# A change to a kernel

A Trainium2 kernel in Tile. Each change is traced through the code before it is run; then its result is given, and at the end why.

## The inputs

From the reference program:

~~~python
D_MODEL = 1024
BATCH = 1
SEQ = 512
DEPTH = 1
DEC_BATCH = 1
DEC_SEQ = 32
PAST_LEN = 256
CHUNK = 64
N_META = 16
D_FF = 2816
D_CONV = 1024
CONV_WIDTH = 3
N_HEADS = 16
QK_NOPE = 64
QK_ROPE = 32
QK_DIM = QK_NOPE + QK_ROPE
V_HEAD = 64
Q_LORA = 384
KV_LORA = 128
ROPE_THETA = 10000.0
RMS_EPS = 1e-6
Q_BLOCK = 128
NEG_INF = -1e30
COL_SIZES = (D_CONV, D_CONV, D_CONV, Q_LORA, KV_LORA, QK_ROPE, D_MODEL, D_MODEL)
D_IN_ALL = sum(COL_SIZES)
kernel_name = "hybrid_shortconv_mla_macaron_stream_step"
_drawn_inputs = setup_inputs
def setup_inputs(seed: int = 0) -> dict:
    key = jax.random.key(seed)
    ks = jax.random.split(key, 32)
    f32 = jnp.float32
    def nrm(k, shape, scale):
        return jax.random.normal(k, shape, f32) * scale
    def gain(k, dim):
        return 1.0 + 0.02 * jax.random.normal(k, (DEPTH, dim), f32)
    return {
        "x_prompt": nrm(ks[0], (BATCH, SEQ, D_MODEL), 1.0),
        "x_sample": nrm(ks[1], (DEC_BATCH, DEC_SEQ, D_MODEL), 1.0),
        "cache_conv": nrm(ks[2], (DEPTH, DEC_BATCH, CONV_WIDTH - 1, D_CONV), 1.0),
        "cache_kv_latent": nrm(ks[3], (DEPTH, DEC_BATCH, PAST_LEN, KV_LORA), 1.0),
        "cache_k_rope": nrm(ks[4], (DEPTH, DEC_BATCH, PAST_LEN, QK_ROPE), 1.0),
        "meta_tokens": nrm(ks[5], (N_META, D_MODEL), 1.0),
        "ffn1_norm": gain(ks[6], D_MODEL),
        "ffn1_w_gate": nrm(ks[7], (DEPTH, D_MODEL, D_FF), D_MODEL ** -0.5),
        "ffn1_w_up": nrm(ks[8], (DEPTH, D_MODEL, D_FF), D_MODEL ** -0.5),
        "ffn1_w_down": nrm(ks[9], (DEPTH, D_FF, D_MODEL), D_FF ** -0.5),
        "mix_norm": gain(ks[10], D_MODEL),
        "w_in_all": nrm(ks[11], (DEPTH, D_MODEL, D_IN_ALL), D_MODEL ** -0.5),
        "conv_w": nrm(ks[12], (DEPTH, CONV_WIDTH, D_CONV), CONV_WIDTH ** -0.5),
        "w_conv_out": nrm(ks[13], (DEPTH, D_CONV, D_MODEL), D_CONV ** -0.5),
        "q_a_norm": gain(ks[14], Q_LORA),
        "w_uq": nrm(ks[15], (DEPTH, Q_LORA, N_HEADS * QK_DIM), Q_LORA ** -0.5),
        "kv_a_norm": gain(ks[16], KV_LORA),
        "w_ukv": nrm(ks[17], (DEPTH, KV_LORA, N_HEADS * (QK_NOPE + V_HEAD)), KV_LORA ** -0.5),
        "q_norm": gain(ks[18], QK_DIM),
        "k_norm": gain(ks[19], QK_DIM),
        "w_mla_out": nrm(ks[20], (DEPTH, N_HEADS * V_HEAD, D_MODEL), (N_HEADS * V_HEAD) ** -0.5),
        "w_out_all": nrm(ks[21], (DEPTH, D_MODEL, D_MODEL), D_MODEL ** -0.5),
        "ffn2_norm": gain(ks[22], D_MODEL),
        "ffn2_w_gate": nrm(ks[23], (DEPTH, D_MODEL, D_FF), D_MODEL ** -0.5),
        "ffn2_w_up": nrm(ks[24], (DEPTH, D_MODEL, D_FF), D_MODEL ** -0.5),
        "ffn2_w_down": nrm(ks[25], (DEPTH, D_FF, D_MODEL), D_FF ** -0.5),
    }
def setup_inputs(seed=0):
    import zlib
    import numpy as np
    out = dict(_drawn_inputs(seed))
    spreads = {}
    factors = {'ffn1_norm': 4.803,
     'q_a_norm': 8.0,
     'kv_a_norm': 2.746,
     'q_norm': 8.0,
     'k_norm': 8.0,
     'ffn2_norm': 7.95,
     'cache_conv': 3.876}
    for name, (base, spread) in spreads.items():
        noise = np.random.default_rng([zlib.crc32(name.encode()), seed]).standard_normal(out[name].shape)
        drawn = base * np.exp(spread * noise) if base else spread * noise
        out[name] = __import__('jax').numpy.asarray(drawn.astype(out[name].dtype))
    for name, factor in factors.items():
        out[name] = (out[name] * factor).astype(out[name].dtype)
    return out
~~~

## The kernel

This version passes the check below.

~~~python
from contextlib import ExitStack
import numpy as np
import concourse.bacc as bacc
import concourse.bass as bass
import concourse.tile as tile
from concourse import mybir
from concourse._compat import with_exitstack
from concourse.bass_utils import run_bass_kernel_spmd
from concourse.masks import make_identity
F32 = mybir.dt.float32
F32R = mybir.dt.float32r
I32 = mybir.dt.int32
AF = mybir.ActivationFunctionType
ALU = mybir.AluOpType
AX = mybir.AxisListType
PSUM = bass.MemoryType.PSUM
DRAM = bass.MemoryType.DRAM
P = 128
D = 1024
KD = D // P
META, SAMP, SEQ, PAST = 16, 32, 512, 256
MS = META + SAMP
T = MS + SEQ
L = SAMP + SEQ
FF = 2816
NF = FF // P
HEADS, NOPE, ROPE, QK, VD = 16, 64, 32, 96, 64
HALF = ROPE // 2
QLORA, KVL = 384, 128
KQ = QLORA // P
EPS = 1e-6
CHUNK = 64
NQ = SEQ // P
G = 4
NG = HEADS // G
OB, OC, OV = 0, D, 2 * D
OQ = 3 * D
OKV = OQ + QLORA
OGC = OKV + KVL + ROPE
OGM = OGC + D
KEYS = PAST + SAMP + META + SEQ
KP = PAST + SAMP
QP = 96
QW = QP + SAMP + SEQ
NEG = -1e30
WMAX = 1152
@with_exitstack
def encoder_step(ctx: ExitStack, tc: tile.TileContext, i, o, dbg=None):
    nc = tc.nc
    V, S, PE, GP = nc.vector, nc.scalar, nc.tensor, nc.gpsimd
    def dma(out, in_):
        return nc.sync.dma_start(out, in_)
    def f(ap):
        return ap.bitcast(F32)
    gp = ctx.enter_context(tc.tile_pool(name="glob", bufs=1))
    wp = ctx.enter_context(tc.tile_pool(name="wts", bufs=3))
    dp = ctx.enter_context(tc.tile_pool(name="spill", bufs=1, space=DRAM))
    ident = gp.tile([P, P], F32, tag="ident", name="ident")
    make_identity(nc, ident)
    ones = gp.tile([P, 1], F32, tag="ones", name="ones")
    GP.memset(ones, 1.0)
    cT = gp.tile([P, 72], F32, tag="cT", name="cT")
    gkv = gp.tile([P, KVL], F32, tag="gkv", name="gkv")
    cs = gp.tile([P, 5, 2, HALF], F32, tag="cs", name="cs")
    xh = gp.tile([P, KD, T], F32R, tag="xh", name="xh")
    xl = gp.tile([P, KD, T], F32R, tag="xl", name="xl")
    r1 = gp.tile([P, 5], F32, tag="r1", name="r1")
    r2 = gp.tile([P, 5], F32, tag="r2", name="r2")
    r3 = gp.tile([P, 5], F32, tag="r3", name="r3")
    gqk = gp.tile([P, 2], F32, tag="gqk", name="gqk")
    y_dram = dp.tile([KD, P, T], F32, tag="y_dram", name="y_dram")
    cy_dram = dp.tile([KD, P, L], F32, tag="cy_dram", name="cy_dram")
    at_dram = dp.tile([KD, P, L], F32, tag="at_dram", name="at_dram")
    G1, GM, G2, GQA, CW, CC = 0, 8, 16, 24, 27, 51
    def split(hi, lo, src):
        S.copy(hi, src)
        V.tensor_sub(lo, src, f(hi))
    def wblock(srcs):
        raw = wp.tile([P, WMAX], F32, tag="wr", name="wr")
        hi = wp.tile([P, WMAX], F32R, tag="wh", name="wh")
        lo = wp.tile([P, WMAX], F32R, tag="wl", name="wl")
        pos = 0
        views = []
        for src in srcs:
            k, c = src.shape[0] // P, src.shape[1]
            dma(
                raw[:, pos : pos + k * c].rearrange("p (k c) -> p k c", c=c),
                src.rearrange("(k p) c -> p k c", p=P),
            )
            views.append(
                tuple(
                    t[:, pos : pos + k * c].rearrange("p (k c) -> p k c", c=c)
                    for t in (hi, lo)
                )
            )
            pos += k * c
        split(hi[:, :pos], lo[:, :pos], raw[:, :pos])
        return views
    def mm3(out, a, b, start, stop):
        PE.matmul(out, a[0], b[0], start=start, stop=False)
        PE.matmul(out, a[0], b[1], start=False, stop=False)
        PE.matmul(out, a[1], b[0], start=False, stop=stop)
    def rsqrt(pool, out, v, n, tag):
        sh = list(v.shape)
        a = pool.tile(sh, F32, tag=tag + "a", name=tag + "a")
        b = pool.tile(sh, F32, tag=tag + "b", name=tag + "b")
        V.tensor_scalar(
            out.bitcast(I32), v.bitcast(I32), -0.5, 1597463007.0, op0=ALU.mult, op1=ALU.add
        )
        for _ in range(3):
            V.tensor_mul(a, out, out)
            V.scalar_tensor_tensor(b, a, -0.5, v, op0=ALU.mult, op1=ALU.mult)
            V.scalar_tensor_tensor(out, b, 1.5, out, op0=ALU.add, op1=ALU.mult)
    def spread(psum, rstd, R, n_ms, meta_first):
        for t in range(5):
            ps = psum.tile([P, 512], F32, tag="acc", name="spread")
            n = P if t < 4 else n_ms
            PE.matmul(
                ps[:, :n],
                rstd[:n, t : t + 1].to_broadcast([n, P]),
                ident[:n, :n],
                start=True,
                stop=True,
            )
            if t < 4:
                V.tensor_copy(R[:, MS + t * P : MS + (t + 1) * P], ps[:, :P])
            elif meta_first:
                V.tensor_copy(R[:, :MS], ps[:, :MS])
            else:
                V.tensor_copy(R[:, META:MS], ps[:, :SAMP])
                if n_ms > SAMP:
                    V.tensor_copy(R[:, :META], ps[:, SAMP:MS])
    def halves(ap, lo=0):
        n = (T - lo) // 2
        return ap[:, lo:].rearrange("p (h n) -> p h n", n=n)
    def ffn(pool, psum, wg, wu, wd, lo, y, R, chunks, done):
        n = (T - lo) // 2
        Rv = halves(R, lo)
        cols = [slice(lo + j * n, lo + (j + 1) * n) for j in range(2)]
        f0 = 0
        for c, nf in enumerate(chunks):
            ah = pool.tile([P, max(chunks), T], F32R, tag="ah", name="ah")
            al = pool.tile([P, max(chunks), T], F32R, tag="al", name="al")
            for j in range(nf):
                fc = slice((f0 + j) * P, (f0 + j + 1) * P)
                acc = []
                for w in (wg, wu):
                    ((wh, wl),) = wblock([w[:, fc]])
                    ps = psum.tile([P, 2, 512], F32, tag="acc", name="gu")
                    for k in range(KD):
                        for q in range(2):
                            mm3(
                                ps[:, q, :n],
                                (wh[:, k], wl[:, k]),
                                (xh[:, k, cols[q]], xl[:, k, cols[q]]),
                                k == 0,
                                k == KD - 1,
                            )
                    acc.append(ps)
                tg = pool.tile([P, 2, n], F32, tag="tg", name="tg", bufs=2)
                V.tensor_mul(tg, acc[0][:, :, :n], Rv)
                sg = pool.tile([P, 2, n], F32, tag="sg", name="sg", bufs=2)
                S.activation(sg, tg, AF.Silu)
                tu = pool.tile([P, 2, n], F32, tag="tu", name="tu", bufs=2)
                V.tensor_mul(tu, acc[1][:, :, :n], Rv)
                V.tensor_mul(tu, tu, sg)
                S.copy(halves(ah[:, j], lo), tu)
                V.tensor_sub(halves(al[:, j], lo), tu, f(halves(ah[:, j], lo)))
            for m in range(KD):
                ((wh, wl),) = wblock([wd[f0 * P : (f0 + nf) * P, m * P : (m + 1) * P]])
                ps = psum.tile([P, 2, 512], F32, tag="acc", name="dn")
                for j in range(nf):
                    for q in range(2):
                        mm3(
                            ps[:, q, :n],
                            (wh[:, j], wl[:, j]),
                            (ah[:, j, cols[q]], al[:, j, cols[q]]),
                            j == 0,
                            j == nf - 1,
                        )
                V.scalar_tensor_tensor(
                    halves(y[:, m], lo), ps[:, :, :n], 0.5, halves(y[:, m], lo),
                    op0=ALU.mult, op1=ALU.add,
                )
                if c == len(chunks) - 1:
                    done(m)
            f0 += nf
    def gained(m, ysrc, gain, lo, sq, tmp):
        g = cT[:, gain + m : gain + m + 1]
        S.activation(xh[:, m, lo:], ysrc, AF.Identity, scale=g)
        V.scalar_tensor_tensor(
            xl[:, m, lo:], ysrc, g, f(xh[:, m, lo:]), op0=ALU.mult, op1=ALU.subtract
        )
        if m == 0:
            GP.tensor_mul(sq[:, lo:], ysrc, ysrc)
        else:
            GP.tensor_mul(tmp[:, lo:], ysrc, ysrc)
            GP.tensor_add(sq[:, lo:], sq[:, lo:], tmp[:, lo:])
    def norm_stats(pool, psum, sq, rstd, meta):
        ps = psum.tile([P, 2, 512], F32, tag="acc", name="stat")[:, 0]
        ms = pool.tile([P, 5], F32, tag="ms", name="ms")
        V.memset(ms, 1.0)
        for t in range(4):
            PE.matmul(
                ps[:, t : t + 1], sq[:, MS + t * P : MS + (t + 1) * P], ones,
                start=True, stop=True,
            )
        if meta:
            sqm = pool.tile([P, MS], F32, tag="sqm", name="sqm")
            GP.tensor_copy(sqm[:, :SAMP], sq[:, META:MS])
            GP.tensor_copy(sqm[:, SAMP:], sq[:, :META])
            PE.matmul(ps[:MS, 4:5], sqm, ones, start=True, stop=True)
        else:
            PE.matmul(ps[:SAMP, 4:5], sq[:, META:MS], ones, start=True, stop=True)
        V.tensor_scalar(ms[:, :4], ps[:, :4], 1.0 / D, EPS, op0=ALU.mult, op1=ALU.add)
        n = MS if meta else SAMP
        V.tensor_scalar(ms[:n, 4:5], ps[:n, 4:5], 1.0 / D, EPS, op0=ALU.mult, op1=ALU.add)
        rsqrt(pool, rstd, ms, 5, "nr")
    def spread2(psum, rstd, R, n=MS):
        for t in range(5):
            if t % 2 == 0:
                ps = psum.tile([P, 2, 512], F32, tag="acc", name="spread")
            m = P if t < 4 else n
            PE.matmul(
                ps[:, t % 2, :m], rstd[:m, t : t + 1].to_broadcast([m, P]), ident[:m, :m],
                start=True, stop=True,
            )
            if t < 4:
                V.tensor_copy(R[:, MS + t * P : MS + (t + 1) * P], ps[:, t % 2, :P])
            else:
                V.tensor_copy(R[:, META:MS], ps[:, t % 2, :SAMP])
                if n > SAMP:
                    V.tensor_copy(R[:, :META], ps[:, t % 2, SAMP:MS])
    kvt = gp.tile([P, 5, KVL + ROPE], F32, tag="kvt", name="kvt")
    R1 = gp.tile([P, T], F32, tag="R", name="R1", bufs=2)
    with ExitStack() as es:
        pool = es.enter_context(tc.tile_pool(name="ffn1", bufs=1))
        y = pool.tile([P, KD, T], F32, tag="y", name="y")
        R2 = gp.tile([P, T], F32, tag="R", name="R2", bufs=2)
        yms = pool.tile([P, KD, MS], F32, tag="yms", name="yms")
        sq = pool.tile([P, T], F32, tag="sq", name="sq")
        tmp = pool.tile([P, T], F32, tag="sqt", name="sqt")
        with tc.tile_pool(name="ps0", bufs=8, space=PSUM) as psum:
            xp = pool.tile([P, 4, D], F32, tag="ah", name="xp")
            xm = pool.tile([P, D], F32, tag="al", name="xm")
            craw = pool.tile([P, P], F32, tag="craw", name="craw")
            for s, n, r in (
                (i["ffn1_norm"], 8, G1), (i["mix_norm"], 8, GM), (i["ffn2_norm"], 8, G2),
                (i["q_a_norm"], 3, GQA),
            ):
                dma(craw[r : r + n], s.rearrange("o (k p) -> (o k) p", p=P))
            dma(craw[CW : CW + 24], i["conv_w"].rearrange("o j (k p) -> (o j k) p", p=P))
            dma(craw[CC : CC + 16], i["cache_conv"].rearrange("o b j (k p) -> (o b j k) p", p=P))
            dma(xm[:META], i["meta_tokens"])
            dma(xm[META:MS], i["x_sample"][0])
            for t in range(4):
                dma(xp[:, t], i["x_prompt"][0, t * P : (t + 1) * P])
            qkr = pool.tile([2, QK], F32, tag="qkr", name="qkr")
            dma(qkr[0:1], i["q_norm"])
            dma(qkr[1:2], i["k_norm"])
            dma(gkv, i["kv_a_norm"].to_broadcast([P, KVL]))
            dma(cs, i["c_rope"])
            ps = psum.tile([P, 512], F32, tag="acc", name="pc")
            PE.transpose(ps[:, : CC + 16], craw[: CC + 16], ident[: CC + 16, : CC + 16])
            V.tensor_copy(cT[:, : CC + 16], ps[:, : CC + 16])
            ps = psum.tile([P, 512], F32, tag="acc", name="pc")
            PE.transpose(ps[:QK, :2], qkr, ident[:2, :2])
            V.tensor_copy(gqk[:QK], ps[:QK, :2])
            ss = pool.tile([P, 5], F32, tag="ss", name="ss")
            V.memset(ss, 1.0)
            for q in range(2):
                c0, c1 = ((0, 304), (304, 560))[q]
                for k in range(KD):
                    ps = psum.tile([P, 512], F32, tag="acc", name="px")
                    kc = slice(k * P, (k + 1) * P)
                    if q == 0:
                        PE.transpose(ps[:, :MS], xm[:MS, kc], ident[:MS, :MS])
                    for j in range(2):
                        t = 2 * q + j
                        off = MS + t * P - c0
                        PE.transpose(ps[:, off : off + P], xp[:, t, kc], ident)
                    src = ps[:, : c1 - c0]
                    g = cT[:, G1 + k : G1 + k + 1]
                    S.activation(xh[:, k, c0:c1], src, AF.Identity, scale=g)
                    V.scalar_tensor_tensor(
                        xl[:, k, c0:c1], src, g, f(xh[:, k, c0:c1]),
                        op0=ALU.mult, op1=ALU.subtract,
                    )
                    V.tensor_copy(y[:, k, c0:c1], src)
            for t in range(5):
                junk = pool.tile([P, D], F32, tag="junk", name="junk")
                src = xp[:, t] if t < 4 else xm[:MS]
                n = P if t < 4 else MS
                S.activation(junk[:n], src, AF.Square, accum_out=ss[:n, t : t + 1])
            ms = pool.tile([P, 5], F32, tag="ms", name="ms")
            V.tensor_scalar(ms, ss, 1.0 / D, EPS, op0=ALU.mult, op1=ALU.add)
            rsqrt(pool, r1, ms, 5, "nr")
            spread(psum, r1, R1, MS, True)
        with tc.tile_pool(name="ps1", bufs=4, space=PSUM) as psum:
            def done(m):
                dma(y_dram[m], y[:, m])
                V.tensor_copy(yms[:, m, :SAMP], y[:, m, META:MS])
                V.tensor_copy(yms[:, m, SAMP:], y[:, m, :META])
                gained(m, y[:, m], GM, 0, sq, tmp)
            ffn(
                pool, psum, i["ffn1_w_gate"][0], i["ffn1_w_up"][0], i["ffn1_w_down"][0],
                0, y, R1, (8, 8, 6), done,
            )
            norm_stats(pool, psum, sq, r2, True)
            wkv = pool.tile([P, KD, KVL + ROPE], F32, tag="wkv", name="wkv")
            dma(wkv, i["w_in_all"][0, :, OKV:OGC].rearrange("(k p) c -> p k c", p=P))
            for k in range(KD):
                V.tensor_scalar_mul(wkv[:, k], wkv[:, k], cT[:, GM + k : GM + k + 1])
            V.memset(kvt[:, 4], 0.0)
            for t in range(5):
                if t % 2 == 0:
                    ps = psum.tile([P, 2, 512], F32, tag="acc", name="kv")
                n = P if t < 4 else MS
                out = ps[:n, t % 2, : KVL + ROPE]
                for k in range(KD):
                    lhs = y[:, k, MS + t * P : MS + (t + 1) * P] if t < 4 else yms[:, k]
                    PE.matmul(out, lhs, wkv[:, k], start=k == 0, stop=k == KD - 1)
                S.copy(kvt[:n, t], out)
            spread2(psum, r2, R2)
    with ExitStack() as es:
        pool = es.enter_context(tc.tile_pool(name="mix", bufs=1))
        psum = es.enter_context(tc.tile_pool(name="ps2", bufs=3, space=PSUM))
        def acc():
            return psum.tile([P, 512], F32, tag="acc", name="acc")
        def tps():
            return psum.tile([P, 512], F32, tag="t", name="t")
        RR = pool.tile([P, T], F32, tag="RR", name="RR")
        GP.tensor_mul(RR, R2, R2)
        sqw = pool.tile([P, 7 * G * NOPE], F32, tag="sqw", name="sqw", bufs=1)
        kpe = pool.tile([P, 7, ROPE], F32, tag="kpe", name="kpe")
        pc = pool.tile([P, 2, KVL], F32, tag="pc", name="pc")
        dma(pc, i["cache_kv_latent"][0, 0].rearrange("(t p) c -> p t c", p=P))
        dma(kpe[:, 5:7], i["cache_k_rope"][0, 0].rearrange("(t p) c -> p t c", p=P))
        V.tensor_mul(kvt, kvt, r2[:, :, None].to_broadcast([P, 5, KVL + ROPE]))
        kv = kvt[:, :, :KVL]
        sqk = sqw[:, : 5 * KVL].rearrange("p (t c) -> p t c", c=KVL)
        V.tensor_mul(sqk, kv, kv)
        sk = pool.tile([P, 5], F32, tag="sk", name="sk")
        rk5 = pool.tile([P, 5], F32, tag="rk5", name="rk5")
        V.reduce_sum(sk, sqk, axis=AX.X)
        V.tensor_scalar(sk, sk, 1.0 / KVL, EPS, op0=ALU.mult, op1=ALU.add)
        rsqrt(pool, rk5, sk, 5, "kr")
        V.tensor_mul(kv, kv, rk5[:, :, None].to_broadcast([P, 5, KVL]))
        V.tensor_mul(kv, kv, gkv[:, None, :].to_broadcast([P, 5, KVL]))
        dma(o[3][0, 0, META:].rearrange("(t p) c -> p t c", p=P), kvt[:, :4, :KVL])
        dma(o[3][0, 0, :META], kvt[SAMP:MS, 4, :KVL])
        dma(o[6][0, 0], kvt[:SAMP, 4, :KVL])
        def rope(x1, x2, cos, sin, y1, y2, shape):
            n = int(np.prod(shape[1:]))
            tmp = []
            for j, (a, b) in enumerate(((x1, cos), (x2, sin), (x2, cos), (x1, sin))):
                t = pool.tile([P, 5 * G * HALF], F32, tag=f"rt{j}", name="rt")
                t = t[:, :n]
                if len(shape) == 4:
                    t = t.rearrange("p (a b c) -> p a b c", b=shape[2], c=shape[3])
                else:
                    t = t.rearrange("p (a c) -> p a c", c=shape[2])
                GP.tensor_mul(t, a, b)
                tmp.append(t)
            GP.tensor_sub(y1, tmp[0], tmp[1])
            GP.tensor_add(y2, tmp[2], tmp[3])
        rope(
            kvt[:, :, KVL : KVL + HALF], kvt[:, :, KVL + HALF :], cs[:, :, 0], cs[:, :, 1],
            kpe[:, :5, :HALF], kpe[:, :5, HALF:], [P, 5, HALF],
        )
        dma(o[4][0, 0, META:].rearrange("(t p) c -> p t c", p=P), kpe[:, :4])
        dma(o[4][0, 0, :META], kpe[SAMP:MS, 4])
        dma(o[7][0, 0], kpe[:SAMP, 4])
        ssr = pool.tile([P, 7], F32, tag="ssr", name="ssr")
        sqr = pool.tile([P, 7, ROPE], F32, tag="sqr", name="sqr")
        V.tensor_mul(sqr, kpe, kpe)
        V.reduce_sum(ssr, sqr, axis=AX.X)
        kvh = pool.tile([P, 7 * P], F32R, tag="kvh", name="kvh")
        kvl = pool.tile([P, 7 * P], F32R, tag="kvl", name="kvl")
        V.memset(f(kvh[:, 512:640]), 0.0)
        V.memset(f(kvl[:, 512:640]), 0.0)
        ps = tps()
        for t in range(4):
            PE.transpose(ps[:, t * P : (t + 1) * P], kvt[:, t, :KVL], ident)
        split(kvh[:, :512], kvl[:, :512], ps)
        ps = tps()
        PE.transpose(ps[:, :MS], kvt[:MS, 4, :KVL], ident[:MS, :MS])
        for t in range(2):
            PE.transpose(ps[:, P + t * P : P + (t + 1) * P], pc[:, t], ident)
        split(kvh[:, 512 : 512 + MS], kvl[:, 512 : 512 + MS], ps[:, :MS])
        split(kvh[:, 640:896], kvl[:, 640:896], ps[:, P : 3 * P])
        qh = pool.tile([P, KQ, L], F32R, tag="qh", name="qh")
        ql = pool.tile([P, KQ, L], F32R, tag="ql", name="ql")
        sqq = pool.tile([P, L], F32, tag="sqq", name="sqq")
        NL = L // 2
        for m in range(KQ):
            ((wh, wl),) = wblock([i["w_in_all"][0, :, OQ + m * P : OQ + (m + 1) * P]])
            g = cT[:, GQA + m : GQA + m + 1]
            for q in range(2):
                ps = acc()[:, :NL]
                c = slice(q * NL, (q + 1) * NL)
                x = slice(META + q * NL, META + (q + 1) * NL)
                for k in range(KD):
                    mm3(ps, (wh[:, k], wl[:, k]), (xh[:, k, x], xl[:, k, x]), k == 0, k == KD - 1)
                S.activation(qh[:, m, c], ps, AF.Identity, scale=g)
                V.scalar_tensor_tensor(
                    ql[:, m, c], ps, g, f(qh[:, m, c]), op0=ALU.mult, op1=ALU.subtract
                )
                if m == 0:
                    S.activation(sqq[:, c], ps, AF.Square)
                else:
                    S.activation(sqw[:, c], ps, AF.Square)
                    GP.tensor_add(sqq[:, c], sqq[:, c], sqw[:, c])
        ps = tps()
        for t in range(4):
            PE.matmul(
                ps[:, t : t + 1], sqq[:, SAMP + t * P : SAMP + (t + 1) * P], ones,
                start=True, stop=True,
            )
        PE.matmul(ps[:SAMP, 4:5], sqq[:, :SAMP], ones, start=True, stop=True)
        mq = pool.tile([P, 5], F32, tag="mq", name="mq")
        rq = pool.tile([P, 5], F32, tag="rq", name="rq")
        rq2 = pool.tile([P, 5], F32, tag="rq2", name="rq2")
        V.memset(mq, 1.0)
        V.scalar_tensor_tensor(
            mq[:, :4], ps[:, :4], 1.0 / QLORA, r2[:, :4], op0=ALU.mult, op1=ALU.mult
        )
        V.scalar_tensor_tensor(
            mq[:SAMP, 4:5], ps[:SAMP, 4:5], 1.0 / QLORA, r2[:SAMP, 4:5],
            op0=ALU.mult, op1=ALU.mult,
        )
        V.tensor_mul(mq, mq, r2)
        V.tensor_scalar_add(mq, mq, EPS)
        rsqrt(pool, rq, mq, 5, "kr")
        V.tensor_mul(rq, rq, r2)
        V.tensor_mul(rq2, rq, rq)
        gs = pool.tile([P, 1], F32, tag="gs", name="gs")
        V.scalar_tensor_tensor(
            gs[:QK], gqk[:QK, 0:1], QK ** -0.5, gqk[:QK, 1:2], op0=ALU.mult, op1=ALU.mult
        )
        KR = QK + 4
        kTh = pool.tile([P, KEYS], F32R, tag="kTh", name="kTh")
        kTl = pool.tile([P, KEYS], F32R, tag="kTl", name="kTl")
        qTh = pool.tile([P, QW], F32R, tag="qTh", name="qTh")
        qTl = pool.tile([P, QW], F32R, tag="qTl", name="qTl")
        cm = sqw[QK:KR, : KEYS + QW]
        dma(cm, i["c_mask"])
        S.copy(kTh[QK:KR], cm[:, :KEYS])
        S.copy(qTh[QK:KR], cm[:, KEYS:])
        V.memset(f(kTl[QK:KR]), 0.0)
        V.memset(f(qTl[QK:KR]), 0.0)
        V.memset(f(qTh[:QK, :QP]), 0.0)
        V.memset(f(qTl[:QK, :QP]), 0.0)
        NV = [META + (t + 1) * P for t in range(NQ)]
        PO = [sum(NV[:t]) + 32 * t for t in range(NQ)]
        pw = pool.tile([P, sum(NV) + 32 * NQ], F32, tag="pw", name="pw")
        for t in range(NQ):
            GP.memset(pw[:, PO[t] : PO[t] + 32], 0.0)
        NT = [512, 384, 256, 256]
        pTh = [pool.tile([P, n], F32R, tag=f"pTh{j}", name="pTh") for j, n in enumerate(NT)]
        pTl = [pool.tile([P, n], F32R, tag=f"pTl{j}", name="pTl") for j, n in enumerate(NT)]
        V.memset(f(pTh[3][:, :P]), 0.0)
        V.memset(f(pTl[3][:, :P]), 0.0)
        pMh = pool.tile([P, 512], F32R, tag="pMh", name="pMh")
        pMl = pool.tile([P, 512], F32R, tag="pMl", name="pMl")
        def expand(g):
            ((u0h, u0l),) = wblock([i["w_uq"][0, : 2 * P, g * G * QK : (g + 1) * G * QK]])
            (u1h, u1l), (kwh, kwl) = wblock(
                [
                    i["w_uq"][0, 2 * P :, g * G * QK : (g + 1) * G * QK],
                    i["w_ukv"][0, :, g * G * P : (g + 1) * G * P],
                ]
            )
            K = pool.tile([P, 7, G, QK], F32, tag="K", name="K")
            Vh = pool.tile([P, 7, G, VD], F32R, tag="Vh", name="Vh")
            Vl = pool.tile([P, 7, G, VD], F32R, tag="Vl", name="Vl")
            for t in range(7):
                ps = acc()
                c = slice(t * P, (t + 1) * P)
                mm3(ps, (kvh[:, c], kvl[:, c]), (kwh[:, 0], kwl[:, 0]), True, True)
                ps = ps.rearrange("p (h c) -> p h c", c=P)
                S.copy(K[:, t, :, :NOPE], ps[:, :, :NOPE])
                split(Vh[:, t], Vl[:, t], ps[:, :, NOPE:])
            sq = sqw.rearrange("p (t h c) -> p t h c", h=G, c=NOPE)
            GP.tensor_mul(sq, K[:, :, :, :NOPE], K[:, :, :, :NOPE])
            vk = pool.tile([P, 7, G], F32, tag="vk", name="vk")
            rk = pool.tile([P, 7, G], F32, tag="rk", name="rk")
            V.reduce_sum(vk, sq, axis=AX.X)
            V.tensor_add(vk, vk, ssr[:, :, None].to_broadcast([P, 7, G]))
            V.tensor_scalar(vk, vk, 1.0 / QK, EPS, op0=ALU.mult, op1=ALU.add)
            rsqrt(pool, rk, vk, 7 * G, "ka")
            V.tensor_mul(
                K[:, :, :, :NOPE], K[:, :, :, :NOPE],
                rk[:, :, :, None].to_broadcast([P, 7, G, NOPE]),
            )
            V.tensor_mul(
                K[:, :, :, NOPE:], kpe[:, :, None, :].to_broadcast([P, 7, G, ROPE]),
                rk[:, :, :, None].to_broadcast([P, 7, G, ROPE]),
            )
            Q = pool.tile([P, 5, G, QK], F32, tag="Q", name="Q")
            for t in range(5):
                ps = acc()[:, : G * QK]
                c = slice(SAMP + t * P, SAMP + (t + 1) * P) if t < 4 else slice(0, P)
                for k in range(KQ):
                    w = (u0h[:, k], u0l[:, k]) if k < 2 else (u1h[:, 0], u1l[:, 0])
                    mm3(ps, (qh[:, k, c], ql[:, k, c]), w, k == 0, k == KQ - 1)
                S.copy(Q[:, t], ps.rearrange("p (h c) -> p h c", c=QK))
            sqv = pool.tile([P, 5 * G * QK], F32, tag="sqv", name="sqv")
            sq = sqv.rearrange("p (t h c) -> p t h c", h=G, c=QK)
            GP.tensor_mul(sqv, Q.rearrange("p t h c -> p (t h c)"), Q.rearrange("p t h c -> p (t h c)"))
            vq = pool.tile([P, 5, G], F32, tag="vq", name="vq")
            rr = pool.tile([P, 5, G], F32, tag="rr", name="rr")
            V.reduce_sum(vq, sq, axis=AX.X)
            V.scalar_tensor_tensor(
                vq, vq, 1.0 / QK, rq2[:, :, None].to_broadcast([P, 5, G]),
                op0=ALU.mult, op1=ALU.mult,
            )
            V.tensor_scalar_add(vq, vq, EPS)
            rsqrt(pool, rr, vq, 5 * G, "qa")
            V.tensor_mul(rr, rr, rq[:, :, None].to_broadcast([P, 5, G]))
            V.tensor_mul(Q, Q, rr[:, :, :, None].to_broadcast([P, 5, G, QK]))
            rope(
                Q[:, :, :, NOPE : NOPE + HALF], Q[:, :, :, NOPE + HALF :],
                cs[:, :, 0, None, :].to_broadcast([P, 5, G, HALF]),
                cs[:, :, 1, None, :].to_broadcast([P, 5, G, HALF]),
                Q[:, :, :, NOPE : NOPE + HALF], Q[:, :, :, NOPE + HALF :], [P, 5, G, HALF],
            )
            return K, Vh, Vl, Q
        def head(h, K, Vh, Vl, Q, at, pS):
            pk = acc()
            for t in range(4):
                PE.transpose(pk[:QK, t * P : (t + 1) * P], K[:, t, h], ident)
            ck = slice(KP + META, KEYS)
            S.activation(kTh[:QK, ck], pk[:QK], AF.Identity, scale=gs[:QK])
            V.scalar_tensor_tensor(
                kTl[:QK, ck], pk[:QK], gs[:QK], f(kTh[:QK, ck]), op0=ALU.mult, op1=ALU.subtract
            )
            pk = acc()
            for t in range(2):
                PE.transpose(pk[:QK, t * P : (t + 1) * P], K[:, 5 + t, h], ident)
            PE.transpose(pk[:QK, PAST : PAST + MS], K[:MS, 4, h], ident[:MS, :MS])
            e = PAST + MS
            PE.transpose(pk[:QK, e : e + SAMP], Q[:SAMP, 4, h], ident[:SAMP, :SAMP])
            S.activation(kTh[:QK, :e], pk[:QK, :e], AF.Identity, scale=gs[:QK])
            V.scalar_tensor_tensor(
                kTl[:QK, :e], pk[:QK, :e], gs[:QK], f(kTh[:QK, :e]),
                op0=ALU.mult, op1=ALU.subtract,
            )
            cq = slice(QP, QP + SAMP)
            split(qTh[:QK, cq], qTl[:QK, cq], pk[:QK, e : e + SAMP])
            pk = acc()
            for t in range(4):
                PE.transpose(pk[:QK, t * P : (t + 1) * P], Q[:, t, h], ident)
            cq = slice(QP + SAMP, QW)
            split(qTh[:QK, cq], qTl[:QK, cq], pk[:QK])
            nm = pool.tile([P, 5], F32, tag="nm", name="nm", bufs=2)
            sm = pool.tile([P, 5], F32, tag="sm", name="sm", bufs=2)
            inv = pool.tile([P, 5], F32, tag="inv", name="inv", bufs=2)
            def score(out, q0, k0, n):
                mm3(
                    out,
                    (qTh[:KR, q0 : q0 + P], qTl[:KR, q0 : q0 + P]),
                    (kTh[:KR, k0 : k0 + n], kTl[:KR, k0 : k0 + n]),
                    True,
                    True,
                )
            def soft(col, src, dst, rows=slice(0, P)):
                V.tensor_reduce(
                    nm[rows, col : col + 1], src, axis=AX.XY if len(src.shape) == 3 else AX.X,
                    op=ALU.max, negate=True,
                )
                S.activation(
                    dst, src, AF.Exp, bias=nm[rows, col : col + 1], accum_out=sm[rows, col : col + 1]
                )
            ps = psum.tile([P, 2, 512], F32, tag="s", name="s", bufs=1)
            q0 = QP + SAMP
            score(ps[:, 0, :192], q0, KP, 192)
            score(ps[:, 0, 192 : 192 + NV[1]], q0 + P, KP, NV[1])
            score(ps[:, 1, : NV[2]], q0 + 2 * P, KP, NV[2])
            def pv(t):
                return pw[:, PO[t] + 32 : PO[t] + 32 + NV[t]]
            soft(0, ps[:, 0, : NV[0]], pv(0))
            soft(1, ps[:, 0, 192 : 192 + NV[1]], pv(1))
            soft(2, ps[:, 1, : NV[2]], pv(2))
            ps = psum.tile([P, 2, 512], F32, tag="s", name="s", bufs=1)
            n = NV[3] // 2
            for j in range(2):
                score(ps[:, j, :n], q0 + 3 * P, KP + j * n, n)
            soft(3, ps[:, :, :n], pv(3).rearrange("p (j n) -> p j n", n=n))
            V.reciprocal(inv[:, :4], sm[:, :4])
            for t in range(NQ):
                V.tensor_scalar_mul(pv(t), pv(t), inv[:, t : t + 1])
            rows = slice(SAMP * h, SAMP * (h + 1))
            ps = tps()
            score(ps[:, :KP], QP - SAMP * h, 0, KP)
            soft(4, ps[rows, :KP], pS[rows], rows)
            V.reciprocal(inv[rows, 4:5], sm[rows, 4:5])
            V.tensor_scalar_mul(pS[rows], pS[rows], inv[rows, 4:5])
            ps = tps()
            for t in range(NQ):
                PE.transpose(ps[:MS, t * P : (t + 1) * P], pw[:, PO[t] : PO[t] + MS], ident)
            split(pMh[:MS], pMl[:MS], ps[:MS])
            for j in range(NQ):
                ps = tps()
                for t in range(j, NQ):
                    a = PO[t] + MS + j * P
                    PE.transpose(ps[:, (t - j) * P : (t - j + 1) * P], pw[:, a : a + P], ident)
                n = (NQ - j) * P
                z = NT[j] - n
                split(pTh[j][:, z:], pTl[j][:, z:], ps[:, :n])
            ov = tps()
            c = slice((h // 2) * 2, (h // 2) * 2 + 2)
            def vv(t, rows=slice(0, P)):
                return tuple(
                    v[rows, t, c].rearrange("p h c -> p (h c)") for v in (Vh, Vl)
                )
            mr = slice(SAMP, MS)
            for j in range(NQ):
                mm3(ov[:, 512 - NT[j] :], vv(j), (pTh[j], pTl[j]), j == 0, False)
            mm3(ov, vv(4, mr), (pMh[mr], pMl[mr]), False, True)
            half = slice((h % 2) * VD, (h % 2 + 1) * VD)
            V.tensor_copy(at[half, h // 2, SAMP:], ov[half])
        def sample_values(Vh, Vl, at, pS):
            ps = tps()
            for j in range(2):
                PE.transpose(ps[:, j * P : (j + 1) * P], pS[:, j * P : (j + 1) * P], ident)
            PE.transpose(ps[:SAMP, 2 * P : 3 * P], pS[:, 2 * P :], ident)
            sh = pool.tile([P, 3, P], F32R, tag="sTh", name="sTh")
            sl = pool.tile([P, 3, P], F32R, tag="sTl", name="sTl")
            split(sh[:, :2], sl[:, :2], ps[:, : 2 * P].rearrange("p (j c) -> p j c", c=P))
            split(sh[:SAMP, 2], sl[:SAMP, 2], ps[:SAMP, 2 * P : 3 * P])
            ov = tps()
            for j, (t, n) in enumerate(((5, P), (6, P), (4, SAMP))):
                mm3(
                    ov[:, : G * VD],
                    (sh[:n, j], sl[:n, j]),
                    tuple(v[:n, t].rearrange("p h c -> p (h c)") for v in (Vh, Vl)),
                    j == 0,
                    j == 2,
                )
            so = pool.tile([P, G * VD], F32, tag="so", name="so")
            S.copy(so, ov[:, : G * VD])
            ps = tps()
            for j in range(2):
                PE.transpose(ps[:, j * P : (j + 1) * P], so[:, j * P : (j + 1) * P], ident)
            for h in range(G):
                half = slice((h % 2) * VD, (h % 2 + 1) * VD)
                a = (h // 2) * P + h * SAMP
                V.tensor_copy(at[half, h // 2, :SAMP], ps[half, a : a + SAMP])
        for g in range(NG):
            K, Vh, Vl, Q = expand(g)
            at = pool.tile([P, G // 2, L], F32, tag="at", name="at")
            pS = pool.tile([P, KP], F32, tag="pS", name="pS")
            for h in range(G):
                head(h, K, Vh, Vl, Q, at, pS)
            sample_values(Vh, Vl, at, pS)
            for j in range(G // 2):
                dma(at_dram[g * (G // 2) + j], at[:, j])
        ncv = pool.tile([P, 4, KD], F32, tag="ncv", name="ncv")
        NC = (T - META + 4) // 2
        C0 = META - 4
        EX = SEQ + 2 + SAMP + 2
        for c in range(KD):
            def project(off, lo, n):
                ((wh, wl),) = wblock([i["w_in_all"][0, :, off + c * P : off + (c + 1) * P]])
                for q in range(2):
                    ps = acc()[:, :n]
                    x = slice(lo + q * n, lo + (q + 1) * n)
                    for k in range(KD):
                        mm3(ps, (wh[:, k], wl[:, k]), (xh[:, k, x], xl[:, k, x]), k == 0, k == KD - 1)
                    yield q, ps, x
            c1 = pool.tile([P, 2 * NC], F32, tag="c1", name="c1")
            for q, ps, x in project(OC, C0, NC):
                V.tensor_mul(c1[:, q * NC : (q + 1) * NC], ps, RR[:, x])
            ext = pool.tile([P, EX], F32, tag="ext", name="ext")
            GP.tensor_copy(
                ext[:, SEQ + 2 : SEQ + 4],
                cT[:, CC : CC + 16].rearrange("p (j k) -> p j k", k=KD)[:, :, c],
            )
            for q, ps, x in project(OV, C0, NC):
                b = q * NC
                if q == 0:
                    V.tensor_mul(ext[:, :2], ps[:, 2:4], c1[:, 2:4])
                    V.tensor_mul(ext[:, SEQ + 4 :], ps[:, 4 : 4 + SAMP], c1[:, 4 : 4 + SAMP])
                    V.tensor_mul(
                        ext[:, 2 : 2 + NC - 36], ps[:, 36:], c1[:, 36:NC]
                    )
                else:
                    V.tensor_mul(ext[:, 2 + NC - 36 : 2 + SEQ], ps, c1[:, NC:])
            GP.tensor_copy(ncv[:, 0:2, c], ext[:, SEQ : SEQ + 2])
            GP.tensor_copy(ncv[:, 2:4, c], ext[:, EX - 2 : EX])
            cv = pool.tile([P, EX - 2], F32, tag="cv", name="cv")
            taps = [cT[:, CW + 8 * j + c : CW + 8 * j + c + 1] for j in range(3)]
            S.activation(cv, ext[:, : EX - 2], AF.Identity, scale=taps[0])
            for j in (1, 2):
                V.scalar_tensor_tensor(
                    cv, ext[:, j : j + EX - 2], taps[j], cv, op0=ALU.mult, op1=ALU.add
                )
            b1 = pool.tile([P, L], F32, tag="b1", name="b1")
            for q, ps, x in project(OB, META, NL):
                V.tensor_mul(b1[:, q * NL : (q + 1) * NL], ps, R2[:, x])
            GP.tensor_mul(b1[:, :SAMP], b1[:, :SAMP], cv[:, SEQ + 2 :])
            GP.tensor_mul(b1[:, SAMP:], b1[:, SAMP:], cv[:, :SEQ])
            dma(cy_dram[c], b1)
        ps = tps()
        PE.transpose(ps[: 4 * KD, :P], ncv.rearrange("p j c -> p (j c)"), ident)
        nco = pool.tile([4 * KD, P], F32, tag="nco", name="nco")
        V.tensor_copy(nco, ps[: 4 * KD, :P])
        for j in range(2):
            dma(o[2][0, 0, j].rearrange("(c p) -> c p", p=P), nco[j * KD : (j + 1) * KD])
            dma(o[5][0, 0, j].rearrange("(c p) -> c p", p=P), nco[(2 + j) * KD : (3 + j) * KD])
    with ExitStack() as es:
        yp = es.enter_context(tc.tile_pool(name="y2", bufs=1))
        y = yp.tile([P, KD, T], F32, tag="y", name="y")
        R3 = gp.tile([P, T], F32, tag="R", name="R3", bufs=2)
        NL = L // 2
        with ExitStack() as es2:
            pool = es2.enter_context(tc.tile_pool(name="late", bufs=1))
            psum = es2.enter_context(tc.tile_pool(name="ps3", bufs=4, space=PSUM))
            sq = pool.tile([P, T], F32, tag="sq", name="sq")
            tmp = pool.tile([P, T], F32, tag="sqt", name="sqt")
            def reload(src):
                hi = pool.tile([P, KD, L], F32R, tag="vh", name="vh")
                lo = pool.tile([P, KD, L], F32R, tag="vl", name="vl")
                for k in range(KD):
                    raw = pool.tile([P, L], F32, tag="raw", name="raw", bufs=3)
                    dma(raw, src[k])
                    split(hi[:, k], lo[:, k], raw)
                return hi, lo
            def project(w, ops, off):
                ((wh, wl),) = wblock([w])
                ps = psum.tile([P, 2, 512], F32, tag="acc", name="late")
                for k in range(KD):
                    for q in range(2):
                        x = slice(off + q * NL, off + (q + 1) * NL)
                        mm3(
                            ps[:, q, :NL], (wh[:, k], wl[:, k]),
                            (ops[0][:, k, x], ops[1][:, k, x]), k == 0, k == KD - 1,
                        )
                return ps[:, :, :NL]
            def gate(off, m):
                ps = project(i["w_in_all"][0, :, off + m * P : off + (m + 1) * P], (xh, xl), META)
                sg = pool.tile([P, 2, NL], F32, tag="sg", name="sg", bufs=3)
                V.tensor_mul(sg, ps, halves(R2, META))
                S.activation(sg, sg, AF.Sigmoid)
                return sg
            cb = pool.tile([P, KD, L], F32, tag="cb", name="cb")
            ops = reload(cy_dram)
            for m in range(KD):
                sg = gate(OGC, m)
                ps = project(i["w_conv_out"][0, :, m * P : (m + 1) * P], ops, 0)
                V.tensor_mul(cb[:, m].rearrange("p (h n) -> p h n", n=NL), ps, sg)
            ops = reload(at_dram)
            mh = pool.tile([P, KD, L], F32R, tag="mh", name="mh")
            ml = pool.tile([P, KD, L], F32R, tag="ml", name="ml")
            for m in range(KD):
                sg = gate(OGM, m)
                ps = project(i["w_mla_out"][0, :, m * P : (m + 1) * P], ops, 0)
                V.tensor_mul(sg, ps, sg)
                sgf = sg.rearrange("p h n -> p (h n)")
                GP.tensor_add(sgf, sgf, cb[:, m])
                split(mh[:, m], ml[:, m], sgf)
            for m in range(KD):
                ps = project(i["w_out_all"][0, :, m * P : (m + 1) * P], (mh, ml), 0)
                yo = pool.tile([P, L], F32, tag="yo", name="yo", bufs=2)
                dma(yo, y_dram[m, :, META:])
                V.tensor_add(
                    halves(y[:, m], META), ps, yo.rearrange("p (h n) -> p h n", n=NL)
                )
                gained(m, y[:, m, META:], G2, META, sq, tmp)
            norm_stats(pool, psum, sq, r3, False)
            spread2(psum, r3, R3, SAMP)
        with ExitStack() as es2:
            pool = es2.enter_context(tc.tile_pool(name="ffn2", bufs=1))
            psum = es2.enter_context(tc.tile_pool(name="ps4", bufs=4, space=PSUM))
            def done(m):
                ps = psum.tile([P, 2, 512], F32, tag="acc", name="yt")
                for t in range(4):
                    PE.transpose(
                        ps[:, 0, t * P : (t + 1) * P], y[:, m, MS + t * P : MS + (t + 1) * P], ident
                    )
                PE.transpose(ps[:SAMP, 1, :P], y[:, m, META:MS], ident)
                ot = pool.tile([P, 4, P], F32, tag="ot", name="ot", bufs=2)
                os = pool.tile([SAMP, P], F32, tag="os", name="os", bufs=2)
                S.copy(ot, ps[:, 0].rearrange("p (t c) -> p t c", c=P))
                V.tensor_copy(os, ps[:SAMP, 1, :P])
                mc = slice(m * P, (m + 1) * P)
                dma(o[0][0, :, mc].rearrange("(t p) c -> p t c", p=P), ot)
                dma(o[1][0, :, mc], os)
            ffn(
                pool, psum, i["ffn2_w_gate"][0], i["ffn2_w_up"][0], i["ffn2_w_down"][0],
                META, y, R3, (8, 8, 6), done,
            )
_OUTS = [
    (1, SEQ, D), (1, SAMP, D), (1, 1, 2, D), (1, 1, META + SEQ, KVL), (1, 1, META + SEQ, ROPE),
    (1, 1, 2, D), (1, 1, SAMP, KVL), (1, 1, SAMP, ROPE),
]
def constants():
    inv = (10000.0 ** (-np.arange(HALF, dtype=np.float64) / HALF)).astype(np.float32)
    pos = np.zeros((P, 5), np.float32)
    for t in range(4):
        pos[:, t] = META + t * P + np.arange(P)
    pos[:SAMP, 4] = META + PAST + np.arange(SAMP)
    pos[SAMP:MS, 4] = np.arange(META)
    ang = (pos[:, :, None] * inv).astype(np.float64)
    c_rope = np.stack([np.cos(ang), np.sin(ang)], axis=2).astype(np.float32)
    mask = np.zeros((4, KEYS + QW), np.float32)
    for t in range(NQ):
        k0 = KP + META + t * P + CHUNK
        mask[t, k0 : k0 + CHUNK] = NEG
        q0 = KEYS + QP + SAMP + t * P
        mask[t, q0 : q0 + CHUNK] = 1.0
    return {"c_rope": c_rope, "c_mask": mask}
def build(inputs, debug=False):
    nc = bacc.Bacc("TRN2", target_bir_lowering=False, num_devices=1, dynamic_dma_scratch_size=1024)
    arrays, ins = {}, {}
    for name, a in list(inputs.items()) + list(constants().items()):
        a = np.ascontiguousarray(a)
        arrays[f"in_{name}_dram"] = a
        ap = nc.dram_tensor(
            f"in_{name}_dram", a.shape, mybir.dt.from_np(a.dtype), kind="ExternalInput"
        ).ap()
        ins[name] = ap
    outs = [
        nc.dram_tensor(f"out_{n}_dram", s, F32, kind="ExternalOutput").ap()
        for n, s in enumerate(_OUTS)
    ]
    dbg = None
    if debug:
        dbg = nc.dram_tensor("dbg", (KD, P, T), F32, kind="ExternalOutput").ap()
    with tile.TileContext(nc) as tc:
        encoder_step(tc, ins, outs, dbg)
    return nc, arrays
def kernel(**inputs):
    nc, arrays = build(inputs)
    r = run_bass_kernel_spmd(nc, [arrays], core_ids=[0])
    return tuple(r.results[0][f"out_{n}_dram"] for n in range(len(_OUTS)))
~~~

## The check

Each version is built for the chip and then run in the instruction-level simulator with its race detector on. The run must end, and the outputs must be finite and agree with the reference within bounds. A version can fail by a data race, a semaphore race, a deadlock, NaN or inf, wrong values, a read of memory that it has not written, or a refusal by the build. The simulator fills memory that was never written with NaN and refuses most reads of bytes that still belong to an earlier tile. Tile gives a tile its slot at its first write; tiles of one tag take their slots in the order in which the code first writes them, while other ready work may be reordered; a deadlock over slots is found when the kernel is built.

## Change 1, to the kernel above

~~~diff
--- before.py
+++ after.py
@@ -43,7 +43,7 @@
 QP = 96
 QW = QP + SAMP + SEQ
 NEG = -1e30
-WMAX = 1152
+WMAX = 1024
 @with_exitstack
 def encoder_step(ctx: ExitStack, tc: tile.TileContext, i, o, dbg=None):
     nc = tc.nc
@@ -75,10 +75,11 @@
     def split(hi, lo, src):
         S.copy(hi, src)
         V.tensor_sub(lo, src, f(hi))
-    def wblock(srcs):
-        raw = wp.tile([P, WMAX], F32, tag="wr", name="wr")
-        hi = wp.tile([P, WMAX], F32R, tag="wh", name="wh")
-        lo = wp.tile([P, WMAX], F32R, tag="wl", name="wl")
+    def wblock(srcs, pool=None, n=WMAX, bufs=3):
+        pool = pool or wp
+        raw = pool.tile([P, n], F32, tag="wr", name="wr", bufs=bufs)
+        hi = pool.tile([P, n], F32R, tag="wh", name="wh", bufs=bufs)
+        lo = pool.tile([P, n], F32R, tag="wl", name="wl", bufs=bufs)
         pos = 0
         views = []
         for src in srcs:
@@ -326,9 +327,11 @@
         pool = es.enter_context(tc.tile_pool(name="mix", bufs=1))
         psum = es.enter_context(tc.tile_pool(name="ps2", bufs=3, space=PSUM))
         def acc():
-            return psum.tile([P, 512], F32, tag="acc", name="acc")
+            return psum.tile([P, 512], F32, tag="acc", name="acc", bufs=2)
+        def facc():
+            return psum.tile([P, 512], F32, tag="f", name="f", bufs=2)
         def tps():
-            return psum.tile([P, 512], F32, tag="t", name="t")
+            return psum.tile([P, 512], F32, tag="t", name="t", bufs=2)
         RR = pool.tile([P, T], F32, tag="RR", name="RR")
         GP.tensor_mul(RR, R2, R2)
         sqw = pool.tile([P, 7 * G * NOPE], F32, tag="sqw", name="sqw", bufs=1)
@@ -464,12 +467,15 @@
         pMh = pool.tile([P, 512], F32R, tag="pMh", name="pMh")
         pMl = pool.tile([P, 512], F32R, tag="pMl", name="pMl")
         def expand(g):
-            ((u0h, u0l),) = wblock([i["w_uq"][0, : 2 * P, g * G * QK : (g + 1) * G * QK]])
+            ((u0h, u0l),) = wblock(
+                [i["w_uq"][0, : 2 * P, g * G * QK : (g + 1) * G * QK]], pool, 896, 2
+            )
             (u1h, u1l), (kwh, kwl) = wblock(
                 [
                     i["w_uq"][0, 2 * P :, g * G * QK : (g + 1) * G * QK],
                     i["w_ukv"][0, :, g * G * P : (g + 1) * G * P],
-                ]
+                ],
+                pool, 896, 2,
             )
             K = pool.tile([P, 7, G, QK], F32, tag="K", name="K")
             Vh = pool.tile([P, 7, G, VD], F32R, tag="Vh", name="Vh")
@@ -664,7 +670,7 @@
             def project(off, lo, n):
                 ((wh, wl),) = wblock([i["w_in_all"][0, :, off + c * P : off + (c + 1) * P]])
                 for q in range(2):
-                    ps = acc()[:, :n]
+                    ps = facc()[:, :n]
                     x = slice(lo + q * n, lo + (q + 1) * n)
                     for k in range(KD):
                         mm3(ps, (wh[:, k], wl[:, k]), (xh[:, k, x], xl[:, k, x]), k == 0, k == KD - 1)
~~~

### Trace

1. The diff, hunk by hunk.
 - `WMAX` goes from 1152 to 1024. It sizes tags "wr", "wh", "wl" in pool "wts" (SBUF, 3 slots each).
 - `wblock` takes `pool`, `n` and `bufs`; the three tiles come from that pool with that width.
 - In the mix section `acc()` and `tps()` get `bufs=2`, and a new `facc()` uses PSUM tag "f" with `bufs=2`.
 - `expand` calls `wblock` twice with `pool, 896, 2`, so tags "wr", "wh", "wl" now also exist in pool "mix".
 - The convolution's `project` takes its PSUM from `facc()`.

2. Widths. Is any block wider than its tile now? The gate and up blocks are `w[:, fc]` with 1024 rows: k = 8, c = 128, so pos ends at 1024. The down blocks have nf = 8, 8, 6, giving 1024, 1024 and 768. The `w_in_all`, `w_conv_out`, `w_mla_out` and `w_out_all` blocks are each 8 * 128 = 1024. In `expand`, the first block has 256 rows by 384 columns, so 2 * 384 = 768. The second has 384 + 512 = 896. With `n` = 896 both fit, and 1024 covers all the others. The slices `[:, :pos]` stay inside.

3. Names. Does `pool` resolve correctly? Inside `wblock`, `pool` is a parameter and `pool = pool or wp` leaves `wp` for every old call. Inside `expand`, `pool` is the enclosing variable, set by `tc.tile_pool(name="mix", bufs=1)` and not rebound until the late section. All four `expand(g)` calls run before that. The truth value of a pool object is defined outside the printed lines. The tile parameter `bufs=` is already used, for instance by tag "tg".

4. PSUM banks. Old: acc 3 + t 3 + s 1 slot of 2 banks = 8. New: acc 2 + f 2 + t 2 + s 2 = 8. The per-partition total of 8 banks is exactly used. Does any code hold more than two tiles of one tag? In `head`, each `pk = acc()` is transposed into, read by `S.activation` and `V.scalar_tensor_tensor` or `split`, and then dropped. The `tps()` tiles go the same way: for j = 0..3 each is transposed into and split before `ov = tps()` is written. `sample_values` uses ps, ov, ps in turn. In `project`, one `facc()` tile is alive per q and its reader follows the `yield`. Two slots are enough for each tag.

5. PSUM accumulation in the moved tile. `mm3(..., k == 0, k == KD - 1)` starts each chain with `start=True` on its own bank, n = 274 or 272 columns, below 512. The Trainium skill's PSUM page says that a starting matmul clears the bits of its whole bank on the quadrants it writes. Each `facc()` tile holds one chain, so no other open group is cleared.

6. Slots of the weight tiles in "mix". For g = 0, the u0 block takes slot 0 and the u1/kw block slot 1 of each tag. Both are read up to the Q matmuls with k = 0, 1 and 2. For g = 1, the u0 block needs slot 0, released after the Q matmuls of g = 0. Do those matmuls need anything of g = 1? They read `qh`, `ql` and the g = 0 weights and write `acc()` tiles copied by `S.copy(Q[:, t], ...)`. No such need exists, so g = 3 proceeds like g = 1 and there is no cycle.

7. SBUF room. "mix" gains 3 tags * 2 slots * 896 * 4 = 21504 bytes per partition, while "wts" loses 3 * 3 * 128 * 4 = 4608. Net growth is 16896 bytes. Does it fit while "glob", "wts" and "mix" are all open?
 "glob": ident 512, ones 32, cT 288, gkv 512, cs 640, xh and xl 8 * 560 * 4 * 2 = 35840, r1 to r3 96, gqk 32, kvt 3200, R 2 * 2240 = 4480. Sum 45632 (small tiles rounded to 32 bytes).
 "wts": 9 * 4096 = 36864.

8. "mix" without the new tags:
 - RR 2240, sqw 7168, kpe 896, pc 1024: 11328.
 - rt0 to rt3 5120, sqr 896, kvh and kvl 7168, qh and ql 13056, sqq 2176: 28416, running 39744.
 - kTh and kTl 6528, qTh and qTl 5120, pw (1344 + 128) * 4 = 5888, the pTh and pTl lists 1408 * 4 * 2 = 11264, pMh and pMl 4096: 32896, running 72640.
 - K 10752, Vh and Vl 14336, Q 7680, sqv 7680: 40448, running 113088.
 - at 4352, pS 1152, sTh and sTl 3072, so 1024: 9600, running 122688.
 - c1 and ext 4384, cv 2208, b1 2176, ncv 128, nco 512: 9408, running 132096.
 - Statistics and `rsqrt` scratch: sk, rk5, kra, krb 128; ssr 32; mq, rq, rq2 96; gs 32; vk, rk 256; kaa, kab 256; vq, rr 192; qaa, qab 192; nm, sm, inv in two slots 192: 1376, running 133472.

9. Totals. Before the change: 45632 + 41472 + 133472 = 220576 bytes. The Trainium skill's SBUF page gives 224 KiB active per partition, 229376 bytes, less the descriptor scratch. The build asks for `dynamic_dma_scratch_size=1024`, which would leave 228352 and a margin of 7776. The old total is above the 208 KiB left by a 16 KiB scratch, which agrees with the smaller scratch being in force. After the change: 45632 + 36864 + 133472 + 21504 = 237472 bytes. That exceeds even the full 229376 by 8096 bytes.

10. Can the estimate be too high by 8096? Rounding adds only a few hundred bytes in all. The pool "ffn1" is already closed and is not counted. All "mix" tags belong to one pool that stays open from RR to nco, and each distinct tag has its own slots, so c1, ext, cv and b1 cannot lie over K or Q. Nothing in the sum overlaps. Dropping all rounding still leaves it thousands of bytes over.

11. The other sections: "late" holds five tiles of 17408 = 87040 plus y 17920, sq, tmp, raw, sg and yo. It fits easily and gains 4608 from the smaller `WMAX`. "ffn1" and "ffn2" likewise gain room.

12. Weighing. Widths, names, PSUM banks, accumulation and slot turnover all close. The one fault is SBUF space in "mix": 237472 bytes asked against at most 229376. It is met on every schedule when the pools are laid out, before anything is simulated. The forecast is that the build refuses the kernel for lack of SBUF space.

Verdict before the run: the build refuses it (chance of passing: 4 in 100).

### Result

The version was refused by the build.

~~~text
ValueError: Not enough space for pool "mix" with 151.375 kb per partition, max_allocated=0 in MemoryType.SB. There was 142.28125 kb per partition left
  Pool allocated at kernel.py:327
  line 841, in kernel: nc, arrays = build(inputs)
  line 838, in build: encoder_step(tc, ins, outs, dbg)
~~~

## Trying a fix

Step 9 of the trace found this: pool "mix" asks for 151.375 kb with 142.28125 kb left, so 9.09375 kb (9312 bytes) is missing. Lowering the default `bufs` from 3 to 2 frees 3 * 1024 * 4 = 12288 bytes of "wts" and keeps the separate weight slots.

~~~diff
--- before.py
+++ after.py
@@ -76,5 +76,5 @@
         S.copy(hi, src)
         V.tensor_sub(lo, src, f(hi))
-    def wblock(srcs, pool=None, n=WMAX, bufs=3):
+    def wblock(srcs, pool=None, n=WMAX, bufs=2):
         pool = pool or wp
         raw = pool.tile([P, n], F32, tag="wr", name="wr", bufs=bufs)
~~~

The room for "mix" rises by 12 kb to 154.28125 kb against 151.375 kb, leaving 2.90625 kb. Every default caller finishes its matmuls on one block before the next call, so two slots create no cycle. `expand` still has two slots for its two live blocks. PSUM stays at 8 banks. The remaining risk is a hidden slot or ordering fault from the new tags, which the space refusal kept from showing. Chance of passing: 90 in 100.

The patched version passed the check.

The figures 151.375 kb and 142.28125 kb come from the build's message; step 9 found the shortage as a total over all open pools. The run confirms that "mix" now fits and that two slots per weight tag pass the check; nothing was run on a chip. The patch cures the fault for the check. It gives up the third slot of "wr", "wh" and "wl" in every default caller, the feed-forward sections included. Cutting only "wr" to one slot in both pools would free 8192 + 3584 = 11776 bytes, also above 9312; that was not run.

## Why change 1 failed

All of a pool's tags, each with its slots, have to fit in what the other open pools leave per partition. The message sets the size of "mix" against the room left, and that size, 155008 bytes, is the sum of its padded tags and slots, of which the change added 21504. Before the change the weight tiles lived only in "wts". With the old `WMAX`, 145696 - 4608 = 141088 bytes were left for the 133504 that "mix" then took, which is why the original fitted.

On a chip. The build refuses this version, so no program exists and nothing reaches a chip.

The trace in hindsight. The forecast was right. Steps 7 to 9 decided it: the net growth of 16896 bytes is correct, and the shortage in "mix" is the real cause. Step 8 is false in "c1 and ext 4384": each is 2192 bytes, padded to 2208, so 4416. Its 9408 should be 9440, its "running 132096" should be 132128 and its "running 133472" should be 133504, and step 9's 220576 and 237472 become 220608 and 237504, or 8128 above 229376 instead of 8096. Step 9's "would leave 228352 and a margin of 7776" is also off: with 82496 bytes for "glob" and "wts", the message implies 228192 and a margin of 7584. Step 3 rested on an unprinted truth value; the size reported for "mix", which equals 133504 + 21504, settles that the new tiles did go there. The PSUM banks and the two slots per tag in `expand` are unchanged in the patched version, which passed.

To carry over. When a change adds tags, slots or width to a pool, add up every tag with its padding and slot count over all pools open at the same time, and set the total against the room per partition: the growth has to fit in the margin that was free plus what the other pools give back.
